# A change to a kernel

A Trainium2 kernel in Tile. Each change is traced through the code before it is run; then its result is given, and at the end why.

## The inputs

From the reference program:

~~~python
D_MODEL = 1024
BATCH = 1
SEQ = 1024
DEPTH = 2
DEC_BATCH = 8
DEC_SEQ = 4
PAST_LEN = 2048
PAGE_SIZE = 128
HEAD_DIM = 64
N_Q_HEADS = 8
N_KV_HEADS = 2
Q_PER_KV = N_Q_HEADS // N_KV_HEADS
ATTN_WIDTH = N_Q_HEADS * HEAD_DIM
KV_WIDTH = N_KV_HEADS * HEAD_DIM
WINDOW = 128
ROPE_THETA = 10000.0
ATTN_SCALE = HEAD_DIM ** -0.5
SSM_HEAD_DIM = 64
N_SSM_HEADS = 16
SSM_WIDTH = N_SSM_HEADS * SSM_HEAD_DIM
N_SSM_GROUPS = 2
HEADS_PER_GROUP = N_SSM_HEADS // N_SSM_GROUPS
D_STATE = 128
CONV_W = 4
CONV_DIM = SSM_WIDTH + 2 * N_SSM_GROUPS * D_STATE
SSD_CHUNK = 128
MIX_WIDTH = ATTN_WIDTH + SSM_WIDTH
SPLITS = [ATTN_WIDTH,
          ATTN_WIDTH + KV_WIDTH,
          ATTN_WIDTH + 2 * KV_WIDTH,
          ATTN_WIDTH + 2 * KV_WIDTH + SSM_WIDTH,
          ATTN_WIDTH + 2 * KV_WIDTH + SSM_WIDTH + CONV_DIM]
IN_PROJ_WIDTH = ATTN_WIDTH + 2 * KV_WIDTH + SSM_WIDTH + CONV_DIM + N_SSM_HEADS
D_FF = -(-8 * D_MODEL // (3 * 256)) * 256
EPS = 1e-6
def setup_inputs(seed: int = 0) -> dict:
    key = jax.random.key(seed)
    ks = jax.random.split(key, 24)
    f32 = jnp.float32
    def nrm(k, shape, scale):
        return jax.random.normal(k, shape, f32) * scale
    n_win = min(WINDOW, PAST_LEN)
    dt0 = jnp.exp(jax.random.uniform(ks[10], (DEPTH, N_SSM_HEADS), f32)
                  * (math.log(0.1) - math.log(0.001)) + math.log(0.001))
    return {
        'x_prompt': nrm(ks[0], (BATCH, SEQ, D_MODEL), 1.0),
        'x_sample': nrm(ks[1], (DEC_BATCH, DEC_SEQ, D_MODEL), 1.0),
        'cache_win_k': nrm(ks[2], (DEPTH, DEC_BATCH, n_win, N_KV_HEADS, HEAD_DIM), 1.0),
        'cache_win_v': nrm(ks[3], (DEPTH, DEC_BATCH, n_win, N_KV_HEADS, HEAD_DIM), 1.0),
        'state_conv': nrm(ks[4], (DEPTH, DEC_BATCH, CONV_W - 1, CONV_DIM), 1.0),
        'state_ssm': nrm(ks[5], (DEPTH, DEC_BATCH, N_SSM_HEADS, SSM_HEAD_DIM, D_STATE), 0.5),
        'norm_mix': 1.0 + nrm(ks[6], (DEPTH, D_MODEL), 0.02),
        'w_in': nrm(ks[7], (DEPTH, D_MODEL, IN_PROJ_WIDTH), D_MODEL ** -0.5),
        'q_norm': 1.0 + nrm(ks[8], (DEPTH, HEAD_DIM), 0.02),
        'k_norm': 1.0 + nrm(ks[9], (DEPTH, HEAD_DIM), 0.02),
        'sinks': nrm(ks[11], (DEPTH, N_Q_HEADS), 0.5),
        'conv_w': nrm(ks[12], (DEPTH, CONV_W, CONV_DIM), CONV_W ** -0.5),
        'conv_b': nrm(ks[13], (DEPTH, CONV_DIM), 0.01),
        'dt_bias': dt0 + jnp.log(-jnp.expm1(-dt0)),
        'a_log': jnp.log(jax.random.uniform(ks[14], (DEPTH, N_SSM_HEADS), f32, 1.0, 16.0)),
        'd_skip': 1.0 + nrm(ks[15], (DEPTH, N_SSM_HEADS), 0.1),
        'ssm_norm': 1.0 + nrm(ks[16], (DEPTH, SSM_WIDTH), 0.02),
        'w_out': nrm(ks[17], (DEPTH, MIX_WIDTH, D_MODEL), MIX_WIDTH ** -0.5),
        'norm_ffn': 1.0 + nrm(ks[18], (DEPTH, D_MODEL), 0.02),
        'w_gate_up': nrm(ks[19], (DEPTH, D_MODEL, 2 * D_FF), D_MODEL ** -0.5),
        'w_down': nrm(ks[20], (DEPTH, D_FF, D_MODEL), D_FF ** -0.5),
    }
def setup_inputs(seed=0):
    import zlib
    import numpy as np
    out = dict(_drawn_inputs(seed))
    spreads = {}
    factors = {'q_norm': 21.354, 'sinks': 42.914, 'conv_b': 2.899, 'ssm_norm': 2.88, 'norm_ffn': 3.295}
    for name, (base, spread) in spreads.items():
        noise = np.random.default_rng([zlib.crc32(name.encode()), seed]).standard_normal(out[name].shape)
        drawn = base * np.exp(spread * noise) if base else spread * noise
        out[name] = __import__('jax').numpy.asarray(drawn.astype(out[name].dtype))
    for name, factor in factors.items():
        out[name] = (out[name] * factor).astype(out[name].dtype)
    return out
~~~

## The kernel

This version passes the check below. Parts that the changes do not touch are left out, as marked.

~~~python
from collections import deque
from contextlib import ExitStack
import numpy as np
import concourse.bass as bass
import concourse.tile as tile
from concourse import mybir
from concourse._compat import with_exitstack
F32 = mybir.dt.float32
F32R = mybir.dt.float32r
I32 = mybir.dt.int32
AF = mybir.ActivationFunctionType
ALU = mybir.AluOpType
AX = mybir.AxisListType
P = 128
L = 2
D = 1024
S = 1024
NB = 8
NS = 32
T = S + NS
TW = 352
NT = 3
KD = 8
FF = 2816
EPS = 1e-6
THETA = 10000.0
PAST = 2048
NEG = -1e30
FBLOCKS = (5, 5, 4, 4, 4)
IN_ORDER = "d x10 x8 x0 x1 x2 z0 x3 z1 x11 z2 x9 x4 z3 x5 z4 x6 z5 x7 z6 v z7 k q0 q1 q2 q3".split()
LATE = [(0, 1), (1, 1), (2, 1), (3, 1), (4, 2), (6, 2)]
AHEAD = 1
WB = 5
BACC = dict(dynamic_dma_scratch_size=1024)
Q0, K0, V0, Z0, X0, DT0 = 0, 512, 640, 768, 1792, 3328
def _shape_constants():
# ... lines 37 to 61 left out
    pos = np.concatenate([np.arange(S), np.tile(PAST + np.arange(4), NB)]).astype(np.float32)
# ... lines 63 to 67 left out
CONST, COFF, COSSIN = _shape_constants()
class Flow:
    def __init__(self, tc):
        self.tc, self.anchor = tc, None
        self.queue, self.slow, self.soon, self.open = deque(), deque(), [], set()
        self.pace = 2
    def push(self, name, gen, after=0):
        self.open.add(name)
        if after:
            self.soon.append([after, lambda: self.queue.append((name, gen))])
        else:
            self.queue.append((name, gen))
    def later(self, f, after=1):
        self.soon.append([after, f])
    def push_slow(self, name, gen, pace=2):
        self.pace = pace
        self.open.add(name)
        self.slow.append((name, gen))
    def step(self, queue=None):
        queue = self.queue if queue is None else queue
        while queue:
            name, gen = queue[0]
            try:
                next(gen)
                return
            except StopIteration:
                queue.popleft()
                self.open.discard(name)
# ... lines 96 to 104 left out
        for _ in range(n + (len(self.queue) > 1)):
# ... lines 106 to 110 left out
    def need(self, *names):
        while any(n in self.open for n in names):
            self.tick()
    def drain(self):
        while self.queue or self.soon or self.slow:
            self.tick()
def tsl(t):
    return slice(t * TW, (t + 1) * TW)
def psl(t):
    return slice(t * TW, min((t + 1) * TW, S))
@with_exitstack
def body(ctx: ExitStack, tc, A, outs):
    nc = tc.nc
    (y_p, y_s, o_wkp, o_wvp, o_convp, o_ssmp, o_wks, o_wvs, o_convs, o_ssms) = outs
    V, SC, G, TE, SY = nc.vector, nc.scalar, nc.gpsimd, nc.tensor, nc.sync
    sb = ctx.enter_context(tc.tile_pool(name="sb", bufs=1))
    ps = ctx.enter_context(tc.tile_pool(name="ps", bufs=1, space=bass.MemoryType.PSUM))
    dr = ctx.enter_context(tc.tile_pool(name="dr", bufs=1, space=bass.MemoryType.DRAM))
    count = [0]
    def mk(tag, shape, dtype=F32, bufs=1):
        count[0] += 1
        return sb.tile(shape, dtype, tag=tag, name=f"{tag}_{count[0]}", bufs=bufs)
    def slot(tag, shape, dtype=F32):
        return mk(tag, shape, dtype, 2 if tag[0] == "F" else 1)
    def bank(tag, bufs):
        count[0] += 1
        return ps.tile([P, 512], F32, tag=tag, name=f"{tag}_{count[0]}", bufs=bufs)
    def gbank():
        return bank("g", 3)
    def pbank():
        return bank("p", 5)
    def bigs():
        return [mk("big", [P, T], bufs=8) for _ in range(8)]
    cst = sb.tile([P, CONST.shape[1]], F32, name="cst")
    SY.dma_start(out=cst[:, 0:P], in_=A["const"][:, 0:P])
    gmr = slot("F1", [16, P])
    SC.dma_start(out=gmr, in_=A["norm_mix"].rearrange("l (k p) -> (l k) p", p=P))
    def C(n):
        o, w = COFF[n]
        return cst[:, o:o + w]
    ident, tri, blk, ones = C("ident"), C("tri"), C("blk"), C("ones")
    x = bigs()
    xr = []
    def load_x(b):
        r = slot(("A0", "A1", "A2", "A3", "A4", "A5", "F3", "F3", "F2")[b], [P, D])
        if b < 8:
            SY.dma_start(out=r, in_=A["x_prompt"][0, b * P:(b + 1) * P, :])
        else:
            SY.dma_start(out=r[0:NS], in_=A["x_sample"].rearrange("b t d -> (b t) d"))
        xr.append(r)
    for b in range(3):
        load_x(b)
    vc = sb.tile([P, 176], F32, name="vc")
    pt = pbank()
    TE.transpose(pt[:, 0:16], gmr, ident[0:16, 0:16])
    V.tensor_copy(vc[:, 0:16], pt[:, 0:16])
    def col(i):
        return vc[:, i:i + 1]
    def g_mix(l, k): return col(l * 8 + k)
    def g_ffn(l, k): return col(16 + l * 8 + k)
    def g_ssm(l, k): return col(32 + l * 8 + k)
    def c_b(l, m): return col(48 + l * 12 + m)
    def g_q(l): return col(72 + l)
    def g_k(l): return col(74 + l)
    def c_w(l, w, m): return col(80 + (l * 4 + w) * 12 + m)
    flow = Flow(tc)
    flip = [0]
    def split(hi, lo, src, eng=None):
        SC.copy(hi, src)
        if eng is None:
            flip[0] += 1
            eng = V if flip[0] % 2 else G
        eng.tensor_tensor(lo, src, hi.bitcast(F32), op=ALU.subtract)
    wlist, wready, load = deque(), {}, [None]
    def load_next():
        k, (fill, nk, cw) = wlist.popleft()
        raw = mk("w", [P, nk, cw], bufs=WB)
        load[0] = fill(raw)
        hi = mk("whi", [P, nk, cw], F32R, bufs=3)
        lo = mk("w", [P, nk, cw], F32R, bufs=WB)
        SC.copy(hi, raw)
        G.tensor_tensor(lo, raw, hi.bitcast(F32), op=ALU.subtract)
        wready[k] = hi, lo
    def weights(key):
        while wlist and (key not in wready or len(wready) <= AHEAD):
            load_next()
        return wready.pop(key)
    def w_cols(w, l, r0, nk, c0, cw):
        src = w[l, r0:r0 + nk * P, c0:c0 + cw].rearrange("(k p) m -> p k m", p=P)
        return lambda raw: SY.dma_start(out=raw, in_=src)
    def mm3(out, w, c0, cw, xs, nk, start=True, stop=True):
        hi, lo = w
        c = slice(c0, c0 + cw)
        for k in range(nk):
            xh, xl = xs(k)
            TE.matmul(out, lhsT=hi[:, k, c], rhs=xh, start=(start and k == 0), stop=False)
            TE.matmul(out, lhsT=hi[:, k, c], rhs=xl, start=False, stop=False)
            TE.matmul(out, lhsT=lo[:, k, c], rhs=xh, start=False, stop=(stop and k == nk - 1))
    def act_tiles():
        return ([mk("ahi", [P, KD, TW], F32R, 3) for _ in range(NT)],
                [mk("alo", [P, KD, TW], F32R, 3) for _ in range(NT)])
    def rsqrt(tag, src, n, bufs=2, scale=1.0, room=None):
        p, w = src.shape
        v, y, a = (room[0:p, i] for i in range(3)) if room is not None else (mk(tag + c, [P, w], bufs=bufs)[0:p] for c in "vya")
        V.tensor_scalar(v, src, 1.0 / n, EPS, op0=ALU.mult, op1=ALU.add)
        V.tensor_scalar(y.bitcast(I32), v.bitcast(I32), 1, None, op0=ALU.arith_shift_right)
# ... lines 217 to 224 left out
    def rstd_of(sq, n):
        w = sq.shape[-1]
        q = w // 4
        pt = pbank()
        for c in range(4):
            TE.matmul(pt[0:q, 16 * c:16 * c + 1], lhsT=sq[:, c * q:(c + 1) * q], rhs=ones[:, 0:1], start=True, stop=True)
        return rsqrt("r4", pt[0:q, 0:64:16], n)
    def on_all(y):
        q = y.shape[0]
        pt = pbank()
        for c in range(4):
            TE.transpose(pt[:, c * q:(c + 1) * q], y[:, c:c + 1].to_broadcast([q, P]), ident[0:q, 0:q])
        return pt[:, 0:4 * q]
    def on_heads(y):
        q = TW // 4
        pt = pbank()
        for a in range(2):
            ye = mk("R", [q, 4, 64], bufs=3)
            V.tensor_copy(ye, y[:, 4 * a:4 * a + 4].unsqueeze(2).to_broadcast([q, 4, 64]))
            for c in range(2):
                TE.transpose(pt[:, (2 * a + c) * q:(2 * a + c + 1) * q], ye[:, 2 * c:2 * c + 2, :].rearrange("p h d -> p (h d)"), ident[0:q, 0:q])
        return pt[:, 0:TW]
    def norm_sq(k, src, acc):
        if k == 0:
            SC.activation(acc, src, AF.Square)
        else:
            sq = mk("nsq", [P, TW], bufs=2)
            SC.activation(sq, src, AF.Square)
            V.tensor_tensor(acc, acc, sq, op=ALU.add)
    def norm_end(x, gcol, u, t, root):
        r = on_all(root)
        for k in range(KD):
            s = mk("nu", [P, TW], bufs=3)
            V.scalar_tensor_tensor(s, x[k][:, tsl(t)], gcol(k), r, op0=ALU.mult, op1=ALU.mult)
            split(u[0][t][:, k, :], u[1][t][:, k, :], s, G if k % 4 else V)
    def accs():
        return [mk("R", [P, 380], bufs=3)[:, 0:TW] for _ in range(NT)]
    def halves(u):
        return lambda t: lambda k: (u[0][t][:, k, :], u[1][t][:, k, :])
    def rows(pairs):
        return lambda t: lambda k: (pairs[k][0][:, tsl(t)], pairs[k][1][:, tsl(t)])
    def accumulate(x, name, nk, xs, norm=None, after=None):
        def one(m, t, w, c0):
            pt = gbank()
            mm3(pt[:, 0:TW], w, c0, P, xs(t), nk)
            d = x[m][:, tsl(t)]
            flow.anchor = V.tensor_tensor(d, pt[:, 0:TW], d, op=ALU.add)
            if norm:
                norm_sq(m, d, norm[2][t])
            flow.tick()
# ... lines 275 to 288 left out
                    def root(t=t):
                        y = rstd_of(acc[t], D)
                        flow.later(lambda: norm_end(x, gcol, u, t, y))
# ... lines 292 to 294 left out
    def spill(x, dst):
        for k in range(KD):
            SY.dma_start(out=dst[k * P:(k + 1) * P, :], in_=x[k])
    xd = [dr.tile([D, T], F32, name=f"xd{l}") for l in range(L)]
    acd = [dr.tile([16, S], F32, name=f"acd{l}") for l in range(L)]
    cbd = [dr.tile([2, NS, P], F32, name=f"cbd{l}") for l in range(L)]
    for l in range(L):
        def win_cols(c0, cw=P, l=l):
            return w_cols(A["w_in"], l, 0, KD, c0, cw), KD, cw
        def q_cols(i, l=l):
            win = A["w_in"][l].rearrange("(k p) m -> p k m", p=P)
            def fill(raw):
                for g in range(2):
                    c0 = Q0 + g * 256 + i * 64
                    d = SY.dma_start(out=raw[:, :, g * 64:g * 64 + 64], in_=win[:, :, c0:c0 + 64])
                return d
            return fill, KD, P
        def attn_rows(m, n, l=l):
            def fill(raw):
                for g in range(2):
                    d = SY.dma_start(out=raw[64 * g:64 * g + 64],
                                 in_=A["w_out"][l, g * 256:g * 256 + 256, m * P:(m + n) * P].rearrange("(i p) m -> p i m", p=64))
                return d
            return fill, 4, n * P
# ... lines 319 to 338 left out
    for _ in range(2):
# ... lines 340 to 343 left out
    s9 = sb.tile([P, 9], F32, name="s9")
    V.memset(s9, 0.0)
    rb = slot("F2", [P, T])
    for t in range(NT):
# ... lines 348 to 353 left out
        def rows_to_columns(src):
            pt = pbank()
            for i, m in enumerate(n):
                TE.transpose(pt[:, i * P:i * P + m], src(i)[0:m], ident[0:m, 0:m])
            return pt[:, 0:w]
        for k in range(KD):
            pt = rows_to_columns(lambda i: xr[3 * t + i][:, k * P:(k + 1) * P])
            (SC.copy if k % 2 and t else V.tensor_copy)(x[k][:, c0:c0 + w], pt)
        y = rsqrt("r3", s9[:, 3 * t:3 * t + 3], D, bufs=1)
        SC.copy(rb[:, c0:c0 + w], rows_to_columns(lambda i: y[:, i:i + 1].to_broadcast([P, P])))
        for k in range(KD):
            s = mk("nu", [P, TW], bufs=3)
# ... lines 366 to 369 left out
    SY.dma_start(out=cst[:, P:], in_=A["const"][:, P:])
    SY.dma_start(out=vrow[0:16], in_=A["norm_ffn"].rearrange("l (k p) -> (l k) p", p=P))
    SY.dma_start(out=vrow[16:32], in_=A["ssm_norm"].rearrange("l (k p) -> (l k) p", p=P))
    SY.dma_start(out=vrow[32:56], in_=A["conv_b"].rearrange("l (k p) -> (l k) p", p=P))
    for hh in range(2):
        SY.dma_start(out=vrow[56:58, hh * 64:hh * 64 + 64], in_=A["q_norm"])
        SY.dma_start(out=vrow[58:60, hh * 64:hh * 64 + 64], in_=A["k_norm"])
    SY.dma_start(out=wrow[0:96], in_=A["conv_w"].rearrange("l w (m p) -> (l w m) p", p=P))
    pt = pbank()
    TE.transpose(pt[:, 0:60], vrow[0:60], ident[0:60, 0:60])
    TE.transpose(pt[:, 80:176], wrow[0:96], ident[0:96, 0:96])
    V.tensor_copy(vc[:, 16:76], pt[:, 0:60])
    V.tensor_copy(vc[:, 80:176], pt[:, 80:176])
    h16 = sb.tile([16, 8], F32, name="h16")
    with nc.allow_non_contiguous_dma(reason="a few small vectors"):
        SY.dma_start(out=h16[:, 0:2], in_=A["dt_bias"].rearrange("l h -> h l"))
        SY.dma_start(out=h16[:, 2:4], in_=A["a_log"].rearrange("l h -> h l"))
        SY.dma_start(out=h16[:, 4:6], in_=A["d_skip"].rearrange("l h -> h l"))
        SY.dma_start(out=h16[0:8, 6:8], in_=A["sinks"].rearrange("l h -> h l"))
    bc16 = sb.tile([P, 48], F32, name="bc16")
    SY.dma_start(out=bc16[:, 0:32], in_=A["a_log"].rearrange("l h -> (l h)").partition_broadcast(P))
    SY.dma_start(out=bc16[:, 32:48], in_=A["sinks"].rearrange("l h -> (l h)").partition_broadcast(P))
    SC.activation(h16[:, 2:4], h16[:, 2:4], AF.Exp)
    V.tensor_scalar(h16[:, 2:4], h16[:, 2:4], -1.0, None, op0=ALU.mult)
    SC.activation(bc16[:, 0:32], bc16[:, 0:32], AF.Exp)
    V.tensor_scalar(bc16, bc16, -1.0, None, op0=ALU.mult)
    def sel(j):
        t = mk("sel", [16, 2, 64], bufs=2)
        G.tensor_copy(t, ident[0:16, 2 * j:2 * j + 2].unsqueeze(2).to_broadcast([16, 2, 64]))
        return t.rearrange("p h d -> p (h d)")
    dcol = sb.tile([P, 8, 2], F32, name="dcol")
    skc = sb.tile([P, 2, 2], F32, name="skc")
    pt = pbank()
    selk = slot("F2", [8, 2, 8, 4, 4])
    for g in range(2):
        V.tensor_copy(selk[:, g].rearrange("p a i t -> p a (i t)"),
                      ident[0:8, 4 * g:4 * g + 4].unsqueeze(2).to_broadcast([8, 4, 4]).unsqueeze(1).to_broadcast([8, 8, 4, 4]))
    for j in range(8):
        TE.matmul(pt[:, 2 * j:2 * j + 2], lhsT=sel(j), rhs=h16[0:16, 4:6], start=True, stop=True)
    for g in range(2):
        TE.matmul(pt[:, 16 + 2 * g:18 + 2 * g], lhsT=selk[:, g].rearrange("p a i t -> p (a i t)"), rhs=h16[0:8, 6:8], start=True, stop=True)
    V.tensor_copy(dcol, pt[:, 0:16].rearrange("p (j l) -> p j l", j=8))
    V.tensor_scalar(skc, pt[:, 16:20].rearrange("p (j l) -> p j l", j=2), -1.0, None, op0=ALU.mult)
    spill(x, xd[0])
    for l in range(L):
        def proj(*parts):
            ws = [weights((l, p[0])) for p in parts]
            for t in range(NT):
                for w, p in zip(ws, parts):
                    pt = gbank()
                    mm3(pt[0:p[1], 0:TW], w, 0, p[1], halves(u)(t), KD)
                    p[2](t, pt)
                    flow.tick()
        dtT = slot("A4", [16, T])
        W = P + NS
        dt, acum, wdec, endx = mk("dt", [P, W]), mk("acum", [P, P]), mk("wdec", [P, P]), mk("endx", [P, P])
        sr = mk("sr", [16, 96 + P])
        def steps():
            t1, t2 = (mk("nsq", [P, 2, TW // 2], bufs=2) for _ in range(2))
            zx, s1, s2, s3 = (t[:, i, 0:W] for t in (t1, t2) for i in range(2))
            V.memset(zx[:, P:W], 0.0)
            pt = pbank()
            for c in range(8):
                TE.transpose(pt[:, c * 16:(c + 1) * 16], dtT[0:16, c * P:(c + 1) * P], ident[0:16, 0:16])
            V.tensor_copy(zx[:, 0:P].rearrange("p (h c) -> p h c", h=16), pt[:, 0:P].rearrange("p (c h) -> p h c", h=16))
            V.tensor_copy(zx[0:16, P:W], dtT[:, S:T])
            V.scalar_tensor_tensor(s1, zx, -1.0, zx, op0=ALU.mult, op1=ALU.min)
            SC.activation(s1, s1, AF.Exp)
            V.tensor_scalar(s2, s1, 2.0, None, op0=ALU.add)
            V.reciprocal(s2, s2)
            V.tensor_tensor(s1, s1, s2, op=ALU.mult)
            V.tensor_tensor(s2, s1, s1, op=ALU.mult)
            V.tensor_scalar(s3, s2, 1.0 / 17.0, None, op0=ALU.mult)
            for n in (15, 13, 11, 9, 7, 5, 3):
                V.scalar_tensor_tensor(s3, s3, 1.0 / n, s2, op0=ALU.add, op1=ALU.mult)
            V.scalar_tensor_tensor(s3, s3, 1.0, s1, op0=ALU.add, op1=ALU.mult)
            V.tensor_scalar(s1, zx, 0.0, None, op0=ALU.max)
            V.scalar_tensor_tensor(dt, s3, 2.0, s1, op0=ALU.mult, op1=ALU.add)
            dtA = s1[:, 0:P]
            V.tensor_tensor(dtA.rearrange("p (h c) -> p h c", h=16), dt[:, 0:P].rearrange("p (h c) -> p h c", h=16),
                            bc16[:, l * 16:l * 16 + 16].unsqueeze(2).to_broadcast([P, 16, 8]), op=ALU.mult)
            yield
            pt = pbank()
            TE.matmul(pt[:, 0:P], lhsT=tri, rhs=dtA, start=True, stop=True)
            TE.matmul(pt[:, P:2 * P], lhsT=ones, rhs=dtA, start=True, stop=True)
            V.tensor_copy(acum, pt[:, 0:P])
            V.tensor_tensor(wdec, pt[:, P:2 * P], acum, op=ALU.subtract)
            SC.activation(wdec, wdec, AF.Exp)
            V.tensor_tensor(wdec, wdec, dt[:, 0:P], op=ALU.mult)
            SC.activation(endx, pt[:, P:2 * P], AF.Exp)
            yield
            pt = pbank()
            TE.transpose(pt[:, 0:P], acum, ident)
            acT = s2[:, 0:P]
            V.tensor_copy(acT, pt[:, 0:P])
            SY.dma_start(out=acd[l].rearrange("h (c q) -> (h c) q", q=P), in_=acT)
            dts = dt[0:16, P:W]
            sac = mk("sac", [16, NB, 4])
            V.tensor_scalar(sac.rearrange("p b t -> p (b t)"), dts, h16[:, 2 + l:3 + l], None, op0=ALU.mult)
            for t in range(1, 4):
                V.tensor_tensor(sac[:, :, t:t + 1], sac[:, :, t:t + 1], sac[:, :, t - 1:t], op=ALU.add)
            V.tensor_copy(sr[:, 0:32], dts)
            V.tensor_tensor(sr[:, 32:64].rearrange("p (b t) -> p b t", t=4), sac[:, :, 3:4].to_broadcast([16, NB, 4]), sac, op=ALU.subtract)
            SC.activation(sr[:, 32:64], sr[:, 32:64], AF.Exp)
            V.tensor_tensor(sr[:, 32:64], sr[:, 32:64], dts, op=ALU.mult)
            SC.activation(sr[:, 64:96], sac.rearrange("p b t -> p (b t)"), AF.Exp)
            s4 = sr[:, 96:96 + P].rearrange("p (b q s) -> p b q s", b=NB, q=4)
            for q in range(4):
                V.tensor_tensor(s4[:, :, q, :], sac[:, :, q:q + 1].to_broadcast([16, NB, 4]), sac, op=ALU.subtract)
            V.tensor_scalar(sr[:, 96:], sr[:, 96:], 0.0, None, op0=ALU.min)
            SC.activation(sr[:, 96:], sr[:, 96:], AF.Exp)
            V.tensor_tensor(sr[:, 96:], sr[:, 96:], C("m4")[0:16], op=ALU.mult)
            yield
        cstT = mk("cstT", [P, 12, 24])
        pt = pbank()
        for i in range(2):
            csr = slot("F1", [24, 768])
            SY.dma_start(out=csr, in_=A["state_conv"][l, :, :, i * 768:i * 768 + 768].rearrange("b t c -> (b t) c"))
            for m in range(6):
                TE.transpose(pt[:, (i * 6 + m) * 24:(i * 6 + m + 1) * 24], csr[:, m * P:(m + 1) * P], ident[0:24, 0:24])
        V.tensor_copy(cstT.rearrange("p m c -> p (m c)"), pt[:, 0:288])
        rc = mk("rc", [P, 12, 27])
        def conv(m, dst):
            prev = [None]
            def evac(t, pt):
                n = min(TW, S - t * TW)
                R = mk("R", [P, 380], bufs=3)
                if t == 0:
# ... lines 498 to 500 left out
                prev[0] = R
                SC.copy(R[:, 3:3 + n], pt[:, 0:n])
                todo = [(dst[:, psl(t)], lambda w: R[:, w:w + n])]
                if n < TW:
                    Rs = R[:, 3 + n:59 + n].rearrange("p (b t) -> p b t", t=7)
                    V.tensor_copy(Rs[:, :, 0:3], cstT[:, m, :].rearrange("p (b t) -> p b t", t=3))
                    SC.copy(Rs[:, :, 3:7], pt[:, n:TW].rearrange("p (b t) -> p b t", t=4))
                    todo.append((dst[:, S:T].rearrange("p (b t) -> p b t", t=4), lambda w: Rs[:, :, w:w + 4]))
                    G.tensor_copy(rc[:, m, 0:3], R[:, n:n + 3])
                    G.tensor_copy(rc[:, m, 3:27].rearrange("p (b t) -> p b t", t=3), Rs[:, :, 4:7])
                for d, r in todo:
                    SC.activation(d, r(0), AF.Identity, bias=c_b(l, m), scale=c_w(l, 0, m))
                    for w in range(1, 4):
                        flow.anchor = V.scalar_tensor_tensor(d, r(w), c_w(l, w, m), d, op0=ALU.mult, op1=ALU.add)
                SC.activation(dst[:, tsl(t)], dst[:, tsl(t)], AF.Silu)
            return f"x{m}", P, evac
        def smalls(tag):
            return mk(tag, [P, 8, NS])
# ... lines 519 to 521 left out
        xdds = mk("xdds", [P, 8, NS], bufs=2)
        eends = mk("eends", [P, 8, NB], bufs=2)
        yiv = yin.rearrange("p j (b t) -> p j b t", t=4)
        ys, groups = [], {}
        def prep(g, ct, bt):
            bk = slot("A1", [P, 8, P])
            cm = slot("A2", [P, 8, P])
            cbs = mk("cbs", [P, P])
            groups[g] = (ct, bk, cm, cbs)
            for h in range(2):
                pt = pbank()
                p2 = pbank()
                for c in range(4):
                    sl = slice((h * 4 + c) * P, (h * 4 + c + 1) * P)
                    TE.transpose(pt[:, c * P:(c + 1) * P], bt[:, sl], ident)
                    TE.matmul(p2[:, c * P:(c + 1) * P], lhsT=bt[:, sl], rhs=ct[:, sl], start=True, stop=True)
                SC.copy(bk[:, h * 4:h * 4 + 4, :], pt.rearrange("p (c n) -> p c n", c=4))
                V.tensor_tensor(cm[:, h * 4:h * 4 + 4, :], p2.rearrange("p (c n) -> p c n", c=4),
                                tri.unsqueeze(1).to_broadcast([P, 4, P]), op=ALU.mult)
                yield
            pr = mk("nu", [P, NB, 4, 4], bufs=3)
            for b in range(NB):
                bs = slice(S + b * 4, S + b * 4 + 4)
                V.tensor_tensor(pr[:, b], ct[:, bs].unsqueeze(2).to_broadcast([P, 4, 4]),
                                bt[:, bs].unsqueeze(1).to_broadcast([P, 4, 4]), op=ALU.mult)
            pt = pbank()
            TE.transpose(pt[0:NS, 0:P], bt[:, S:T], ident)
            tok = mk("nu", [NS, P], bufs=3)
            V.tensor_copy(tok, pt[0:NS, 0:P])
            SY.dma_start(out=cbd[l][g], in_=tok)
            pt = pbank()
            TE.matmul(pt[:, 0:P], lhsT=ones, rhs=pr.rearrange("p b q s -> p (b q s)"), start=True, stop=True)
            V.tensor_copy(cbs, pt[:, 0:P])
            yield
        def ssd(j):
            g, y = j // 4, ys[j]
            ct, bk, cm, cbs = groups[g]
            H = slot("A4", [P, 8, P])
            bcs, tts, xds, pys = {}, {}, {}, {}
            for hf in range(2):
                sl = slice(hf * 512, hf * 512 + 512)
                bc = bcs[hf] = slot("F1", [P, 2, 512])
                SY.dma_start(out=bc, in_=acd[l][2 * j:2 * j + 2, sl].partition_broadcast(P))
                px = pbank()
                for c in range(4):
                    TE.transpose(px[:, c * P:(c + 1) * P], y[:, (hf * 4 + c) * P:(hf * 4 + c + 1) * P], ident)
                xd2 = xds[hf] = slot("F3", [P, 2, 4, 2, 64])
                for i, src in ((1, wdec), (0, dt)):
                    v = src[:, 2 * j * 8:2 * j * 8 + 16].rearrange("p (h c) -> p c h", h=2)[:, hf * 4:hf * 4 + 4, :]
                    V.tensor_tensor(xd2[:, i], px.rearrange("p (c h d) -> p c h d", c=4, h=2),
                                    v.unsqueeze(3).to_broadcast([P, 4, 2, 64]), op=ALU.mult)
                tt = tts[hf] = slot("F2", [P, 2, 512])
                for hh in range(2):
                    for c in range(4):
                        cc = (2 * j + hh) * 8 + hf * 4 + c
                        V.tensor_scalar(tt[:, hh, c * P:(c + 1) * P], bc[:, hh, c * P:(c + 1) * P],
                                        acum[:, cc:cc + 1], 0.0, op0=ALU.subtract, op1=ALU.min)
                SC.activation(tt, tt, AF.Exp)
                SC.activation(bc, bc, AF.Exp)
                G.tensor_tensor(bc, bc, ct[:, sl].unsqueeze(1).to_broadcast([P, 2, 512]), op=ALU.mult)
                V.tensor_tensor(tt, tt, cm[:, hf * 4:hf * 4 + 4, :].rearrange("p c q -> p (c q)").unsqueeze(1).to_broadcast([P, 2, 512]), op=ALU.mult)
                yield
            for hf in range(2):
                tt, xd2 = tts[hf], xds[hf]
                pS = pbank()
                for c in range(4):
                    TE.matmul(pS[:, c * P:(c + 1) * P], lhsT=bk[:, hf * 4 + c, :],
                              rhs=xd2[:, 1, c].rearrange("p h d -> p (h d)"), start=True, stop=True)
                for c in range(4):
                    ci = hf * 4 + c
                    if ci == 0:
                        V.tensor_copy(H[:, 0, :], pS[:, 0:P])
                    else:
                        for hh in range(2):
                            cc = (2 * j + hh) * 8 + ci
                            hs = slice(hh * 64, hh * 64 + 64)
                            V.scalar_tensor_tensor(H[:, ci, hs], H[:, ci - 1, hs], endx[:, cc:cc + 1],
                                                   pS[:, c * P + hh * 64:c * P + hh * 64 + 64], op0=ALU.mult, op1=ALU.add)
                py = pys[hf] = pbank()
                for c in range(4):
                    q = slice(c * P, (c + 1) * P)
                    for hh in range(2):
                        TE.matmul(py[hh * 64:hh * 64 + 64, q], lhsT=xd2[:, 0, c, hh, :], rhs=tt[:, hh, q],
                                  start=(c == 0), stop=False)
                yield
            for hf in range(2):
                sl = slice(hf * 512, hf * 512 + 512)
                py, bc = pys[hf], bcs[hf]
                for c in range(4):
                    ci = hf * 4 + c
                    q = slice(c * P, (c + 1) * P)
                    for hh in range(2):
                        if ci:
                            TE.matmul(py[hh * 64:hh * 64 + 64, q], lhsT=H[:, ci - 1, hh * 64:hh * 64 + 64], rhs=bc[:, hh, q],
                                      start=False, stop=(c == 3))
                V.scalar_tensor_tensor(y[:, sl], y[:, sl], dcol[:, j, l:l + 1], py, op0=ALU.mult, op1=ALU.add)
                if hf == 0:
                    yield
            pt = pbank()
            TE.transpose(pt[:, 0:P], H[:, 7, :], ident)
            ho = mk("ho", [P, P])
            SC.copy(ho, pt[:, 0:P])
            SY.dma_start(out=o_ssmp[l, 0, 2 * j:2 * j + 2].rearrange("h p n -> (h p) n"), in_=ho)
            yield
        def ssd_samples(j):
            G.tensor_copy(xss[:, j, :], ys[j][:, S:T])
            se = sel(j)
            yield
            cbs = groups[j // 4][3]
            pt = pbank()
            TE.matmul(pt[:, 0:96 + P], lhsT=se, rhs=sr, start=True, stop=True)
            V.tensor_tensor(xdts[:, j, :], xss[:, j, :], pt[:, 0:32], op=ALU.mult)
            V.tensor_tensor(xdds[:, j, :], xss[:, j, :], pt[:, 32:64], op=ALU.mult)
            V.tensor_copy(eacs[:, j, :], pt[:, 64:96])
            V.tensor_copy(eends[:, j, :], pt[:, 64:96].rearrange("p (b t) -> p b t", t=4)[:, :, 3])
            mb = mk("mb", [P, NB, 4, 4])
            V.tensor_tensor(mb.rearrange("p b q s -> p (b q s)"), pt[:, 96:96 + P], cbs, op=ALU.mult)
            V.tensor_tensor(mb, mb, xdts[:, j, :].rearrange("p (b s) -> p b s", s=4).unsqueeze(2).to_broadcast([P, NB, 4, 4]), op=ALU.mult)
            V.tensor_reduce(yit[:, j, :], mb.rearrange("p b q s -> p (b q) s"), axis=AX.X, op=ALU.add)
        def both(j):
            s = ssd_samples(j)
            for i, _ in enumerate(ssd(j)):
                if i < 2:
                    next(s, None)
                yield
        def hpn(states, g, b):
            return states[l, b, 8 * g:8 * g + 8].rearrange("(j h) p n -> (h p) j n", h=2)
        def stream(g):
            ct = groups[g][0]
            def fetch(b):
                sc = mk("sc", [P, 2, 4, P])
                SY.dma_start(out=sc[:, 0], in_=hpn(A["state_ssm"], g, b))
                return sc
            for b in range(NB):
                sc = fetch(b)
                for _ in range(3):
                    yield
                pt = pbank()
                for jj in range(4):
                    TE.transpose(pt[:, jj * P:(jj + 1) * P], sc[:, 0, jj, :], ident)
                SC.copy(sc[:, 1], pt.rearrange("p (j m) -> p j m", j=4))
                yield
                pt = pbank()
                for jj in range(4):
                    TE.matmul(pt[:, jj * 4:jj * 4 + 4], lhsT=sc[:, 1, jj, :], rhs=ct[:, S + b * 4:S + b * 4 + 4], start=True, stop=True)
                V.tensor_copy(yiv[:, 4 * g:4 * g + 4, b, :], pt[:, 0:16].rearrange("p (j t) -> p j t", j=4))
                yield
        gaccs = {}
        def zgate(j):
            if j % 4 == 0:
                gaccs[j // 4] = slot("A3", [P, T])
            y, gacc = ys[j], gaccs[j // 4]
            def evac(t, pt):
                n = min(TW, S - t * TW)
                sz = mk("nu", [P, TW], bufs=3)
                SC.activation(sz[:, 0:n], pt[:, 0:n], AF.Silu)
                if n < TW:
                    SC.activation(zs[:, j, :], pt[:, n:TW], AF.Silu)
                ysl, ga = y[:, psl(t)], gacc[:, psl(t)]
                flow.anchor = V.tensor_tensor(ysl, ysl, sz[:, 0:n], op=ALU.mult)
                if j % 4 == 0:
                    SC.activation(ga, ysl, AF.Square)
                else:
                    SC.activation(sz[:, 0:n], ysl, AF.Square)
                    G.tensor_tensor(ga, ga, sz[:, 0:n], op=ALU.add)
            return f"z{j}", P, evac
        def gnorm(g):
            pt = pbank()
            for c in range(8):
                TE.matmul(pt[:, 16 * c:16 * c + 1], lhsT=gaccs[g][:, c * P:(c + 1) * P], rhs=ones[:, 0:1], start=True, stop=True)
            y = rsqrt("rk", pt[:, 0:P:16], 512)
            yield
            yield
            for h in range(2):
                r = pbank()
                for c in range(4):
                    TE.transpose(r[:, c * P:(c + 1) * P], y[:, 4 * h + c:4 * h + c + 1].to_broadcast([P, P]), ident)
                sl = slice(h * 512, h * 512 + 512)
                for j in range(4 * g, 4 * g + 4):
                    V.scalar_tensor_tensor(ys[j][:, sl], ys[j][:, sl], g_ssm(l, j), r, op0=ALU.mult, op1=ALU.mult)
                yield
        def xs(j):
            ys.append(mk("big", [P, T], bufs=8))
            proj(conv(j, ys[j]))
            flow.push(f"ssd{j}", both(j))
        def z(j):
            flow.need(f"ssd{j}")
            proj(zgate(j))
        ct = slot("A0", [P, T])
        bt = mk("big", [P, T], bufs=8)
        proj(("d", 16, lambda t, pt: V.tensor_scalar(dtT[:, tsl(t)], pt[0:16, 0:TW], h16[:, l:l + 1], None, op0=ALU.add)),
             conv(10, ct))
        flow.push("steps", steps())
        proj(conv(8, bt))
        flow.push("prep0", prep(0, ct, bt))
        xs(0)
        xs(1)
# ... lines 719 to 725 left out
        z(1)
        ct = slot("A5", [P, T])
        bt = mk("big", [P, T], bufs=8)
        proj(conv(11, ct))
        z(2)
        proj(conv(9, bt))
        flow.need("ssd3")
        flow.push("prep1", prep(1, ct, bt))
        xs(4)
        z(3)
# ... lines 736 to 743 left out
        vT = slot("A0", [P, T])
        proj(("v", P, lambda t, pt: SC.copy(vT[:, tsl(t)], pt[:, 0:TW])))
        z(7)
        flow.push("gn1", gnorm(1))
        vtok = slot("A1", [P, 8, P])
        vsm = mk("vsm", [NS, P])
        def vtoks():
            for h in range(2):
                pt = pbank()
                for c in range(4):
                    TE.transpose(pt[:, c * P:(c + 1) * P], vT[:, (h * 4 + c) * P:(h * 4 + c + 1) * P], ident)
                SC.copy(vtok[:, h * 4:h * 4 + 4, :], pt.rearrange("p (c n) -> p c n", c=4))
            pt = pbank()
            TE.transpose(pt[0:NS, 0:P], vT[:, S:T], ident)
            V.tensor_copy(vsm, pt[0:NS, 0:P])
        vtoks()
        cos = slot("F1", [P, T])
        sin = slot("F1", [P, T])
        SY.dma_start(out=cos, in_=A["cs"][0])
        SY.dma_start(out=sin, in_=A["cs"][1])
        rq = mk("rq", [P, 4, 8, 2])
        pq = []
        def rope(d, t):
            rot = mk("nu", [P, TW], bufs=3)
            for b in range(4):
                s = b ^ 1
                SC.copy(rot[b * 32:b * 32 + 32], d[s * 32:s * 32 + 32])
            V.tensor_tensor(d, d, cos[:, tsl(t)], op=ALU.mult)
            G.tensor_tensor(rot, rot, sin[:, tsl(t)], op=ALU.mult)
            V.tensor_tensor(d, d, rot, op=ALU.add)
        ksum = []
        def kproj(t, pt):
            sq = mk("nsq", [P, TW], bufs=2)
            d = kT[:, tsl(t)]
            SC.activation(sq, pt[:, 0:TW], AF.Square)
            SC.copy(d, pt[:, 0:TW])
            def rest():
                q = TW // 4
                if not ksum:
                    ksum.append(pbank())
                for c in range(4):
                    o = 8 * t + 2 * c
                    TE.matmul(ksum[0][0:q, o:o + 2], lhsT=sq[:, c * q:(c + 1) * q], rhs=blk[:, 0:P:64], start=True, stop=True)
                if t == 2:
                    flow.push("kn", knorm(rsqrt("r8", ksum[0][0:q, 0:24], 64)))
            flow.later(rest, 0)
        def knorm(y):
            yield
            for t in range(NT):
                d = kT[:, tsl(t)]
                V.scalar_tensor_tensor(d, d, g_k(l), on_heads(y[:, 8 * t:8 * t + 8]), op0=ALU.mult, op1=ALU.mult)
                rope(d, t)
                yield
        def qproj(i):
            def evac(t, pt):
                sq = mk("nsq", [P, TW], bufs=2)
                d = qT[i][:, tsl(t)]
                SC.activation(sq, pt[:, 0:TW], AF.Square)
                SC.activation(d, pt[:, 0:TW], AF.Copy, scale=g_q(l))
                def rest():
                    p = pq[0] if pq else pbank()
                    if not pq:
                        pq.append(p)
                    a, end = t * TW, min((t + 1) * TW, S)
                    while a < end:
                        n, r0 = a // P, a % P
                        m = min(end, (n + 1) * P) - a
                        o = 16 * i + 2 * n
                        TE.matmul(p[r0:r0 + m, o:o + 2], lhsT=sq[:, a - t * TW:a - t * TW + m], rhs=blk[:, 0:P:64], start=True, stop=True)
# ... lines 813 to 818 left out
        def qnorm():
            y = rsqrt("rq", pq[0][:, 0:64 + 4 * NS], 64, room=slot("F2", [P, 3, 64 + 4 * NS]))
            V.tensor_scalar(rq.rearrange("p i n g -> p (i n g)"), y[:, 0:64], -0.125, None, op0=ALU.mult)
            for i in range(4):
                ds = qT[i][:, S:T]
                V.tensor_tensor(ds, ds, y[:, 64 + NS * i:64 + NS * i + NS], op=ALU.mult)
# ... lines 825 to 841 left out
        def conv_states():
            for i in range(3):
                pt = pbank()
                for m in range(4):
                    TE.transpose(pt[0:27, m * P:(m + 1) * P], rc[:, i * 4 + m, :], ident)
                ro = slot("F2", [27, 512])
                V.tensor_copy(ro, pt[0:27, :])
                SY.dma_start(out=o_convp[l, 0, :, i * 512:(i + 1) * 512], in_=ro[0:3])
                SY.dma_start(out=o_convs[l, :, :, i * 512:(i + 1) * 512].rearrange("b t c -> (b t) c"), in_=ro[3:27])
                yield
# ... lines 852 to 862 left out
        def mixed(t, pt):
            q3[2](t, pt)
            for j in range(8):
                split(mix[0][t][:, j, :], mix[1][t][:, j, :], ys[j][:, tsl(t)])
# ... lines 867 to 870 left out
        sinkb = bc16[:, 32 + l * 8:40 + l * 8]
        def score(s, ps, keep, scale, sink, m):
            V.tensor_tensor_reduce(s, ps, keep, scale, sink, ALU.add, ALU.min, m)
        def softmax(s, m, sc):
            n, w = s.shape[1:3]
            den = mk("sd", [P, 4], bufs=2)
            for i in range(n):
                SC.activation(s[:, i], s[:, i], AF.Exp, bias=m[:, i:i + 1], scale=-1.0, accum_out=den[:, i:i + 1])
            V.reciprocal(den, den)
            for i in range(n):
                sc.tensor_scalar(s[:, i, 0:w - 1], s[:, i, 0:w - 1], den[:, i:i + 1], None, op0=ALU.mult)
        S_, PT_ = {}, {}
        kring = mk("xs3", [P, 3, 2, P], F32R)
        klow = (kring[:, 2], mk("nu", [P, 2, P], F32R, bufs=3))
        def places(n):
            return ((n - n % 2, n - 1 + n % 2) if n else (0,))
# ... lines 887 to 920 left out
        def transp(n):
            for g in range(2):
                s = S_.pop((n, g))
                pT = PT_[n, g] = slot("F3", [P, 2, 4, P])
                for h in range(len(places(n))):
                    pt = pbank()
                    for i in range(4):
                        TE.transpose(pt[:, i * P:(i + 1) * P], s[:, i, h * P:(h + 1) * P], ident)
                    (V.tensor_copy if g else SC.copy)(pT[:, h], pt.rearrange("p (i q) -> p i q", i=4))
        def pv(n):
            po = pbank()
            blocks = places(n)
            for h, kb in enumerate(blocks):
                for g in range(2):
                    TE.matmul(po[64 * g:64 * g + 64, :], lhsT=vtok[:, kb, 64 * g:64 * g + 64],
                              rhs=PT_[n, g][:, h].rearrange("p i q -> p (i q)"), start=(h == 0), stop=(h == len(blocks) - 1))
            for i in range(4):
                (V.tensor_copy if i % 2 else SC.copy)(qT[i][:, n * P:(n + 1) * P], po[:, i * P:(i + 1) * P])
# ... lines 939 to 1026 left out
        def one_ssm(m, w):
            for t in range(NT):
                pt = gbank()
                mm3(pt[:, 0:TW], w, 0, P, halves(mix)(t), 8)
                d = x[m][:, tsl(t)]
                V.tensor_tensor(d, pt[:, 0:TW], d, op=ALU.add)
                flow.tick(2 if (m * 3 + t) % 4 == 3 else 1)
# ... lines 1034 to 1047 left out
        def root(t):
            roots[t] = rstd_of(acc[t], D)
        for m in range(8):
            w = weights((l, "attn", m))
            for t in range(NT):
# ... lines 1053 to 1067 left out
                flow.tick()
        def hpair(f, hh, hl, swap):
            ws = [weights((l, "gu", part, f)) for part in range(2)]
            sg = {}
# ... lines 1072 to 1101 left out
        def out_half(b, h):
            w = P if b < 8 else NS
            yt = slot(out_tags[0], [P, 512])
            out_tags.rotate(-1)
            pt = pbank()
            for k in range(4):
                TE.transpose(pt[0:w, k * P:(k + 1) * P], x[h * 4 + k][:, b * P:b * P + w], ident)
            (V.tensor_copy if b % 2 else SC.copy)(yt[0:w], pt[0:w, :])
            dst = y_p[0, b * P:b * P + P] if b < 8 else y_s.rearrange("b t d -> (b t) d")
            SY.dma_start(out=dst[:, h * 512:h * 512 + 512], in_=yt[0:w])
        def out_halves(h, blocks):
            for b in blocks:
                out_half(b, h)
                yield
        def out_blocks(t):
            if t is None:
                flow.push("oa", out_halves(0, range(9)))
            else:
                flow.push(f"o{t}", out_halves(1, ((0, 1), (2, 3, 4), (5, 6, 7, 8))[t]), after=1)
# ... lines 1121 to 1143 left out
_INS = ["x_prompt", "x_sample", "cache_win_k", "cache_win_v", "state_conv", "state_ssm", "norm_mix", "w_in", "q_norm",
        "k_norm", "sinks", "conv_w", "conv_b", "dt_bias", "a_log", "d_skip", "ssm_norm", "w_out", "norm_ffn",
        "w_gate_up", "w_down"]
_OUTS = [(1, S, D), (NB, 4, D), (L, 1, 128, 2, 64), (L, 1, 128, 2, 64), (L, 1, 3, 1536), (L, 1, 16, 64, 128),
         (L, NB, 128, 2, 64), (L, NB, 128, 2, 64), (L, NB, 3, 1536), (L, NB, 16, 64, 128)]
def build(nc, shapes):
    A = {n: nc.dram_tensor(f"in_{n}_dram", s, F32, kind="ExternalInput").ap() for n, s in shapes.items()}
    outs = [nc.dram_tensor(f"out_{i}_dram", s, F32, kind="ExternalOutput").ap() for i, s in enumerate(_OUTS)]
    with tile.TileContext(nc, schedule_with_timeline_sim=True) as tc:
        body(tc, A, outs)
def kernel(**inputs):
    import concourse.bacc as bacc
    from concourse.bass_utils import run_bass_kernel_spmd
    nc = bacc.Bacc("TRN2", target_bir_lowering=False, num_devices=1, **BACC)
    host = {n: np.ascontiguousarray(inputs[n]) for n in _INS}
    host["const"], host["cs"] = CONST, COSSIN
    build(nc, {n: a.shape for n, a in host.items()})
    r = run_bass_kernel_spmd(nc, [{f"in_{n}_dram": a for n, a in host.items()}], core_ids=[0])
    return tuple(r.results[0][f"out_{i}_dram"] for i in range(len(_OUTS)))
~~~

## The check

Each version is built for the chip and then run in the instruction-level simulator with its race detector on. The run must end, and the outputs must be finite and agree with the reference within bounds. A version can fail by a data race, a semaphore race, a deadlock, NaN or inf, wrong values, a read of memory that it has not written, or a refusal by the build. The simulator fills memory that was never written with NaN and refuses most reads of bytes that still belong to an earlier tile. Tile gives a tile its slot at its first write; tiles of one tag take their slots in the order in which the code first writes them, while other ready work may be reordered; a deadlock over slots is found when the kernel is built.

## Change 1, to the kernel above

~~~diff
--- before.py
+++ after.py
@@ -574,15 +574,14 @@
                 for hh in range(2):
                     for c in range(4):
                         cc = (2 * j + hh) * 8 + hf * 4 + c
-                        V.tensor_scalar(tt[:, hh, c * P:(c + 1) * P], bc[:, hh, c * P:(c + 1) * P],
-                                        acum[:, cc:cc + 1], 0.0, op0=ALU.subtract, op1=ALU.min)
-                SC.activation(tt, tt, AF.Exp)
+                        SC.activation(tt[:, hh, c * P:(c + 1) * P], bc[:, hh, c * P:(c + 1) * P], AF.Relu, bias=acum[:, cc:cc + 1], scale=-1.0)
+                SC.activation(tt, tt, AF.Exp, scale=-1.0)
                 SC.activation(bc, bc, AF.Exp)
                 G.tensor_tensor(bc, bc, ct[:, sl].unsqueeze(1).to_broadcast([P, 2, 512]), op=ALU.mult)
                 V.tensor_tensor(tt, tt, cm[:, hf * 4:hf * 4 + 4, :].rearrange("p c q -> p (c q)").unsqueeze(1).to_broadcast([P, 2, 512]), op=ALU.mult)
                 yield
             for hf in range(2):
-                tt, xd2 = tts[hf], xds[hf]
+                xd2 = xds[hf]
                 pS = pbank()
                 for c in range(4):
                     TE.matmul(pS[:, c * P:(c + 1) * P], lhsT=bk[:, hf * 4 + c, :],
@@ -597,13 +596,16 @@
                             hs = slice(hh * 64, hh * 64 + 64)
                             V.scalar_tensor_tensor(H[:, ci, hs], H[:, ci - 1, hs], endx[:, cc:cc + 1],
                                                    pS[:, c * P + hh * 64:c * P + hh * 64 + 64], op0=ALU.mult, op1=ALU.add)
+            yield
+            for hf in range(2):
+                tt, xd2 = tts[hf], xds[hf]
                 py = pys[hf] = pbank()
                 for c in range(4):
                     q = slice(c * P, (c + 1) * P)
                     for hh in range(2):
                         TE.matmul(py[hh * 64:hh * 64 + 64, q], lhsT=xd2[:, 0, c, hh, :], rhs=tt[:, hh, q],
                                   start=(c == 0), stop=False)
-                yield
+            yield
             for hf in range(2):
                 sl = slice(hf * 512, hf * 512 + 512)
                 py, bc = pys[hf], bcs[hf]
@@ -615,8 +617,6 @@
                             TE.matmul(py[hh * 64:hh * 64 + 64, q], lhsT=H[:, ci - 1, hh * 64:hh * 64 + 64], rhs=bc[:, hh, q],
                                       start=False, stop=(c == 3))
                 V.scalar_tensor_tensor(y[:, sl], y[:, sl], dcol[:, j, l:l + 1], py, op0=ALU.mult, op1=ALU.add)
-                if hf == 0:
-                    yield
             pt = pbank()
             TE.transpose(pt[:, 0:P], H[:, 7, :], ident)
             ho = mk("ho", [P, P])
@@ -648,24 +648,33 @@
             return states[l, b, 8 * g:8 * g + 8].rearrange("(j h) p n -> (h p) j n", h=2)
         def stream(g):
             ct = groups[g][0]
-            def fetch(b):
-                sc = mk("sc", [P, 2, 4, P])
-                SY.dma_start(out=sc[:, 0], in_=hpn(A["state_ssm"], g, b))
-                return sc
-            for b in range(NB):
-                sc = fetch(b)
-                for _ in range(3):
+            for q in range(2):
+                for jp in range(2):
+                    sc = mk("sc", [P, 4, 2, P])
+                    j0 = 8 * g + 4 * jp
+                    for b in range(4):
+                        SY.dma_start(out=sc[:, b], in_=A["state_ssm"][l, 4 * q + b, j0:j0 + 4].rearrange("(j h) p n -> (h p) j n", h=2))
+                    for _ in range(3):
+                        yield
+                    for h in range(2):
+                        pt = pbank()
+                        for i in range(4):
+                            TE.transpose(pt[:, i * P:(i + 1) * P], sc[:, 2 * h + i // 2, i % 2, :], ident)
+                        SC.copy(sc[:, 2 * h:2 * h + 2], pt.rearrange("p (b j m) -> p b j m", b=2, j=2))
+                        yield
+                    pt = pbank()
+                    for b in range(4):
+                        TE.matmul(pt[32 * b:32 * b + 32, 0:2 * P], lhsT=ct[:, S:T], rhs=sc[:, b].rearrange("p j m -> p (j m)"),
+                                  start=True, stop=True, tile_position=(0, 32 * b))
+                    y4 = mk("nsq", [P, 2, P], bufs=2)
+                    SC.copy(y4.rearrange("p j m -> p (j m)"), pt[:, 0:2 * P])
                     yield
-                pt = pbank()
-                for jj in range(4):
-                    TE.transpose(pt[:, jj * P:(jj + 1) * P], sc[:, 0, jj, :], ident)
-                SC.copy(sc[:, 1], pt.rearrange("p (j m) -> p j m", j=4))
-                yield
-                pt = pbank()
-                for jj in range(4):
-                    TE.matmul(pt[:, jj * 4:jj * 4 + 4], lhsT=sc[:, 1, jj, :], rhs=ct[:, S + b * 4:S + b * 4 + 4], start=True, stop=True)
-                V.tensor_copy(yiv[:, 4 * g:4 * g + 4, b, :], pt[:, 0:16].rearrange("p (j t) -> p j t", j=4))
-                yield
+                    pt = pbank()
+                    for j in range(2):
+                        TE.transpose(pt[:, j * 256:j * 256 + P], y4[:, j, :], ident)
+                    own = pt.rearrange("p (j c) -> p j c", j=2)[:, :, 16 * q:16 * q + 144].rearrange("p j (b x) -> p j b x", x=36)
+                    V.tensor_copy(yiv[:, 4 * g + 2 * jp:4 * g + 2 * jp + 2, 4 * q:4 * q + 4, :], own[:, :, :, 0:4])
+                    yield
         gaccs = {}
         def zgate(j):
             if j % 4 == 0:
~~~

### Trace

1. The diff, in order.
- Hunk a (`ssd`): eight `V.tensor_scalar` per half become `SC.activation(..., AF.Relu, bias=acum[...], scale=-1.0)`, and the Exp over `tt` gains `scale=-1.0`. Tags F1, F2.
- Hunks b and c: the `pS`/`H` loop runs for both halves, then one yield, then both `py` banks, then one yield. Tag p.
- Hunk d: the yield inside the last `hf` loop goes.
- Hunk e (`stream`): four trips over (q, jp) replace eight over b. `sc` becomes [P,4,2,P], four column-tiled matmuls share a bank, `y4` is new under tag "nsq", and a strided evacuation writes `yiv`.

2. Hunk a, values. The old form was exp(min(bc - acum, 0)). The new form is r = relu(-bc + acum) = max(acum - bc, 0), then exp(-r), which is the same function. The bias is a [P,1] fp32 SBUF column, which the Trainium skill lists as a legal ACTIVATE operand. The 2 x 4 calls cover all of tt [P,2,512], each a 128-column block. Does the in-place `SC.activation(bc, bc, AF.Exp)` destroy `bc` too early? The Relu calls read `bc` earlier in the code, and Tile records the write-after-read on that tile. Accuracy is unchanged: scaling by -1 is exact and one rounding follows.

3. Hunks b and c, state chain. hf=0 writes H[:,0..3], hf=1 reads H[:,3] and writes 4..7. The order hf 0, hf 1 is kept, and `xd2 = xds[hf]` is reset in each loop, so neither loop uses the other half's tile. `tt` is set from `tts[hf]` in the second loop, before its use.

4. PSUM groups in `py`. At c=0, hh=0 starts on partitions 0-63 and hh=1 on 64-127, different quadrants. Bits of the whole bank there are cleared; c=1..3 with start=False find their columns clear and overwrite. The later `H` matmuls add. For hf=0, c=0 there is no addition, correctly. py0 and py1 are two tiles and so two banks; does anything reset bits in them before the last loop? Only the owner writes a live tile's bank.

5. Bank count. At the yield after both `py`, two of the five p banks are held. A slow `stream` step may then run. Each of its sections allocates at most one `pt` and evacuates it before the next yield, so it holds none across a yield. The old code also held py0 and py1 together. The last section adds one `pt` for `H[:,7]`, after both `py` are consumed. No shortage follows.

6. Yields. `ssd` gave 2+2+1+1 = 6 and now gives 2+1+1+1 = 5. `both` calls `next(s, None)` at i=0 and i=1. `ssd_samples` has one yield, so two calls finish it. Both still occur during the first two sections. The name leaves `flow.open` only when the generator ends, so `flow.need` still holds.

7. Hunk e, load. For g=1, jp=1: j0=12, heads 12..15, rearranged to [128,2,128] = `sc[:, b]`. At q=1, b=3 the sample is 7, the last. Bytes per partition: 4*2*128*4 = 4096, the same as the old [P,2,4,P]. All four b are loaded before they are read.

8. In-place transposes. h=0: i=0..3 read sc[:,0,0], [0,1], [1,0], [1,1] into pt columns 0..511. The copy puts them back as (b j m), the same places. h=1 reads sc[:,2..3], untouched by h=0. The copy waits for the transposes through `pt`, and these have read `sc`. Afterwards each sc[:,b,j] is [n, m].

9. Matmuls. lhsT = ct[:, 1024:1056] is [128,32], rhs is [128,256], and out is pt[32b:32b+32, 0:256]: 1024 bytes, inside one bank. `tile_position=(0, 32*b)` matches row start 0 and output start 0/32/64/96, as the Trainium skill's tensor-engine page requires. Could the four starts clear each other's bits? Each covers its own 32-partition quadrant, and nothing accumulates. Could they collide in the bank? The row tile is the same and only the column tile differs, which the PSUM page of the Trainium skill allows in one bank. Row 32b+tok holds every token against sample 4q+b's state.

10. `y4` copies all 128 partitions and 256 columns, all written. Its 1024 bytes fit below the 1408 of "nsq". The transposes give pt[m, j*256 + 32b + tok], in columns 0..127 and 256..383.

11. Is the diagonal pick right, and does it read unwritten PSUM? The slice 16q:16q+144 is split as 4 x 36 and x is 0..3, so column = 16q + 36b + t = 32b + 4(4q+b) + t. That is exactly token t of sample 4q+b in block b. First: q=0, b=0 gives 0..3. Middle: q=0, b=2 gives 72..75 = 64+8. Last: q=1, b=3 gives 124..127. The slice nominally reaches column 159 but the elements read stop at 127, so all were written. The shape [P,2,4,4] matches yiv[:, 4g+2jp : +2, 4q:4q+4, :]; over the four trips all eight samples and four pairs of the group are filled. VectorE reads one PSUM input and writes SBUF.

12. "nsq" slots. `steps` holds both slots across yields; could `y4` be caught there? `stream` reads `groups[g]`, which `prep` sets, and prep0 is queued behind `steps` in the same FIFO, so `steps` of that layer has been fully issued before prep0 starts. `kproj` and `qproj` hold one `sq` until `rest`. `y4` is held for one yield, so at most one slot is held by each at that point; where `stream` is pushed, and the body of `tick`, are left out, so the exact overlap cannot be traced. `y4`'s reader depends on no `sq`, so no printed line closes a cycle.

13. `ct` lifetime: `stream` now has 4 x 7 = 28 sections against 40, so it tends to end earlier before `vT` takes A0. `hpn` is still defined for the omitted code; `fetch` is gone and no printed line outside `stream` calls it.

14. Weighing. No fault is established. The riskiest new access is the strided read of `pt` after the column-tiled matmuls; 32b + 4(4q+b) + t closes it for value and for written bytes. Residual risk lies in the "nsq" interleaving and in the builder's handling of `tile_position`. The forecast is a pass.

Verdict before the run: it passes the check (chance of passing: 85 in 100).

### Result

The version passed the check. It also gave the right result on a Trainium2 chip.

## Why change 1 passed

A near version produced NaN or inf:

~~~text
NonfiniteError: dt.float32@F1_220_1365_set:[[1024, 128], [1, 128]]_acted has 487 nonfinite elements, 2.972412109375%
~~~

From that version to this one:

~~~diff
--- before.py
+++ after.py
@@ -462,5 +462,4 @@
             TE.transpose(pt[:, 0:P], acum, ident)
             acT = s2[:, 0:P]
-            V.tensor_scalar(acum, acum, -1.0, None, op0=ALU.mult)
             V.tensor_copy(acT, pt[:, 0:P])
             SY.dma_start(out=acd[l].rearrange("h (c q) -> (h c) q", q=P), in_=acT)
@@ -576,10 +575,9 @@
                     for c in range(4):
                         cc = (2 * j + hh) * 8 + hf * 4 + c
-                        SC.activation(tt[:, hh, c * P:(c + 1) * P], bc[:, hh, c * P:(c + 1) * P], AF.Exp, bias=acum[:, cc:cc + 1])
+                        SC.activation(tt[:, hh, c * P:(c + 1) * P], bc[:, hh, c * P:(c + 1) * P], AF.Relu, bias=acum[:, cc:cc + 1], scale=-1.0)
+                SC.activation(tt, tt, AF.Exp, scale=-1.0)
                 SC.activation(bc, bc, AF.Exp)
                 G.tensor_tensor(bc, bc, ct[:, sl].unsqueeze(1).to_broadcast([P, 2, 512]), op=ALU.mult)
-                for hh in range(2):
-                    V.scalar_tensor_tensor(tt[:, hh], tt[:, hh], 1.0, cm[:, hf * 4:hf * 4 + 4, :].rearrange("p c q -> p (c q)"),
-                                           op0=ALU.min, op1=ALU.mult)
+                V.tensor_tensor(tt, tt, cm[:, hf * 4:hf * 4 + 4, :].rearrange("p c q -> p (c q)").unsqueeze(1).to_broadcast([P, 2, 512]), op=ALU.mult)
                 yield
             for hf in range(2):
~~~

The easiest break is the decay `exp(bc - acum)`. The product with `cm` uses it only where `tri` keeps the pair, but the block computes every pair. `acum` is a running sum of `dt` times a negative rate, so in the discarded triangle `bc - acum` is positive and can pass fp32's exp limit.

`AF.Relu` with `bias=acum[:, cc:cc + 1], scale=-1.0` gives max(acum - bc, 0). `SC.activation(tt, tt, AF.Exp, scale=-1.0)` therefore sees a non-positive argument and returns at most about 1, before `cm` zeroes the unwanted half. This is the old `min(bc - acum, 0)`, clamped before the exponential.

The near version negated `acum` and ran `AF.Exp` straight on `bc`, clamping only afterwards with `op0=ALU.min`. The message's 128 by 128 view fits one such block: 487 of 16384 is 2.972%. The tag F1 and the step of 1024 fit `bc` ([P, 2, 512]), likely named as the activation's input; the message does not print the line. The deciding rule, from code and message, is that the checker refuses a nonfinite intermediate, even one a later minimum would turn into 1.

On a chip an infinity would likely become 1 and then 0 under the mask; not run for the near version.

The trace in hindsight. The forecast was right. Step 2 decided this point: it derived max(acum - bc, 0) and exp(-r), which carries the bound, but it spoke of equality and accuracy and never asked whether the exponential could overflow. The counts hold: 2+1+1+1 = 5 sections in `ssd`, 4 x 7 = 28 against 40 in `stream`, 4096 bytes for `sc`, 1024 under 1408 for `y4`, and columns up to 127 read from each half of `pt`. Step 12 rested partly on left-out lines (`tick` and the push of `stream`); the successful build and run settle the "nsq" slots for this schedule. They also settle the builder's acceptance of `tile_position=(0, 32 * b)`. The chip run gave the right result.

To carry over. When a clamp around an exponential is rewritten or moved to another engine, check that it bounds the argument before the exponential, including in entries a later mask discards, and check the sign of bias and scale together.
